# A change to a kernel

A Trainium2 kernel in Tile. Each change is traced through the code before it is run; then its result is given, and at the end why.

## The inputs

From the reference program:

~~~python
D_MODEL = 1024
BATCH = 1
SEQ = 256
DEPTH = 1
D_RNN = 1024
RNN_BLOCKS = 16
RNN_BW = D_RNN // RNN_BLOCKS
CONV_W = 4
LRU_C = 8.0
N_HEADS = 16
N_KV = 4
HEAD_DIM = 64
GROUP = N_HEADS // N_KV
WINDOW = 128
BLOCK_Q = 128
Q_DIM = N_HEADS * HEAD_DIM
KV_DIM = N_KV * HEAD_DIM
N_EXPERTS = 32
TOP_K = 4
D_FF = 1024
SWIGLU_LIMIT = 7.0
SWIGLU_ALPHA = 1.702
MOE_BLOCK = 128
EPS = 1e-6
SPLITS = (D_RNN, D_RNN, Q_DIM, KV_DIM, KV_DIM, D_MODEL, D_MODEL)
D_IN = sum(SPLITS)
kernel_name = "hybrid_rglru_swa_sink_moe_block"
_drawn_inputs = setup_inputs
def setup_inputs(seed: int = 0) -> dict:
    key = jax.random.key(seed)
    ks = jax.random.split(key, 24)
    f32 = jnp.float32
    L = DEPTH
    def nrm(k, shape, scale):
        return jax.random.normal(k, shape, f32) * scale
    def gain(k, shape):
        return 1.0 + 0.05 * jax.random.normal(k, shape, f32)
    u = jax.random.uniform(ks[12], (L, D_RNN), f32, 0.9, 0.999)
    sig = u ** (1.0 / LRU_C)
    rg_lambda = jnp.log(sig) - jnp.log1p(-sig)
    return {
        "x": nrm(ks[0], (BATCH, SEQ, D_MODEL), 1.0),
        "c": nrm(ks[1], (BATCH, D_MODEL), 1.0),
        "w_ada": nrm(ks[2], (L, D_MODEL, 6 * D_MODEL), 0.5 * D_MODEL ** -0.5),
        "b_ada": nrm(ks[3], (L, 6 * D_MODEL), 0.02),
        "norm_pre_mix": gain(ks[4], (L, D_MODEL)),
        "norm_post_mix": gain(ks[5], (L, D_MODEL)),
        "norm_pre_ffn": gain(ks[6], (L, D_MODEL)),
        "norm_post_ffn": gain(ks[7], (L, D_MODEL)),
        "w_in": nrm(ks[8], (L, D_MODEL, D_IN), D_MODEL ** -0.5),
        "b_in": nrm(ks[9], (L, D_IN), 0.02),
        "conv_w": nrm(ks[10], (L, CONV_W, D_RNN), CONV_W ** -0.5),
        "conv_b": nrm(ks[11], (L, D_RNN), 0.02),
        "rg_w_a": nrm(ks[13], (L, RNN_BLOCKS, RNN_BW, RNN_BW), RNN_BW ** -0.5),
        "rg_b_a": nrm(ks[14], (L, D_RNN), 0.02),
        "rg_w_x": nrm(ks[15], (L, RNN_BLOCKS, RNN_BW, RNN_BW), RNN_BW ** -0.5),
        "rg_b_x": nrm(ks[16], (L, D_RNN), 0.02),
        "rg_lambda": rg_lambda,
        "attn_sinks": nrm(ks[17], (L, N_HEADS), 0.5),
        "w_o_rnn": nrm(ks[18], (L, D_RNN, D_MODEL), D_RNN ** -0.5),
        "w_o_attn": nrm(ks[19], (L, Q_DIM, D_MODEL), Q_DIM ** -0.5),
        "w_out": nrm(ks[20], (L, D_MODEL, D_MODEL), D_MODEL ** -0.5),
        "router_w": nrm(ks[21], (L, D_MODEL, N_EXPERTS), D_MODEL ** -0.5),
        "router_b": nrm(ks[22], (L, N_EXPERTS), 0.01),
        "moe_w1": nrm(jax.random.fold_in(ks[23], 0), (L, N_EXPERTS, D_MODEL, 2 * D_FF), D_MODEL ** -0.5),
        "moe_b1": nrm(jax.random.fold_in(ks[23], 1), (L, N_EXPERTS, 2 * D_FF), 0.02),
        "moe_w2": nrm(jax.random.fold_in(ks[23], 2), (L, N_EXPERTS, D_FF, D_MODEL), D_FF ** -0.5),
        "moe_b2": nrm(jax.random.fold_in(ks[23], 3), (L, N_EXPERTS, D_MODEL), 0.02),
    }
def setup_inputs(seed=0):
    import zlib
    import numpy as np
    out = dict(_drawn_inputs(seed))
    spreads = {}
    factors = {'norm_post_ffn': 4.123,
     'rg_b_a': 8.0,
     'rg_b_x': 8.0,
     'attn_sinks': 4.331,
     'router_b': 3.359,
     'moe_b1': 8.0,
     'moe_b2': 8.0}
    for name, (base, spread) in spreads.items():
        noise = np.random.default_rng([zlib.crc32(name.encode()), seed]).standard_normal(out[name].shape)
        drawn = base * np.exp(spread * noise) if base else spread * noise
        out[name] = __import__('jax').numpy.asarray(drawn.astype(out[name].dtype))
    for name, factor in factors.items():
        out[name] = (out[name] * factor).astype(out[name].dtype)
    return out
~~~

## The kernel

This version passes the check below. Parts that the changes do not touch are left out, as marked.

~~~python
import math
from contextlib import ExitStack
import concourse.bass as bass
import concourse.tile as tile
from concourse import mybir
from concourse._compat import with_exitstack
F32 = mybir.dt.float32
I32 = mybir.dt.int32
AF = mybir.ActivationFunctionType
OP = mybir.AluOpType
AX = mybir.AxisListType
ENG = mybir.EngineType
P = 128
D = 1024
S = 256
KC = D // P
NH = 16
E = 32
CAP = 64
NR = S // CAP
# ... lines 21 to 23 left out
RING = 14
NEG = -1.0e30
BIG = 3.0e38
VEC = {}
_o = 0
for _n, _w in (("b_ada", 48), ("n_pre_mix", 8), ("n_post_mix", 8), ("n_pre_ffn", 8), ("n_post_ffn", 8),
               ("b_xr", 8), ("b_gr", 8), ("b_q", 8), ("b_k", 2), ("b_ga_r", 8), ("b_ga_a", 8),
               ("cw0", 8), ("cw1", 8), ("cw2", 8), ("cw3", 8), ("cb", 8), ("rba", 8), ("rbx", 8), ("lam", 8)):
    VEC[_n] = (_o, _w)
    _o += _w
NVEC = _o
# ... lines 35 to 41 stand in the diff
    big = ctx.enter_context(tc.tile_pool(name="big", bufs=1))
    ring = ctx.enter_context(tc.tile_pool(name="ring", bufs=RING))
    tmp = ctx.enter_context(tc.tile_pool(name="tmp", bufs=12))
    sm = ctx.enter_context(tc.tile_pool(name="sm", bufs=2))
    def wtile(src, shape):
        t = ring.tile([P] + list(shape), F32, name="w", tag="w")
        nc.sync.dma_start(out=t, in_=src)
# ... lines 49 to 92 stand in the diff
    ada = consts.tile([P, 48], F32, name="ada")
    def ada_tile(i, js):
        wt = wtile(w_ada[i], (2, D))
# ... lines 96 to 167 stand in the diff
    nc.vector.tensor_scalar(lt[:, 1], lt[:, 0], 2.0, None, op0=OP.add)
    nc.vector.reciprocal(lt[:, 1], lt[:, 1])
    nc.vector.tensor_tensor(lt[:, 0], lt[:, 0], lt[:, 1], op=OP.mult)
    nc.vector.tensor_tensor(lt[:, 1], lt[:, 0], lt[:, 0], op=OP.mult)
    nc.vector.tensor_scalar(lt[:, 2], lt[:, 1], 1.0 / 17, 1.0 / 15, op0=OP.mult, op1=OP.add)
    for n in (13, 11, 9, 7, 5, 3, 1):
        nc.vector.tensor_tensor(lt[:, 2], lt[:, 2], lt[:, 1], op=OP.mult)
        nc.vector.tensor_scalar(lt[:, 2], lt[:, 2], 1.0 / n, None, op0=OP.add)
    nc.vector.scalar_tensor_tensor(lt[:, 2], lt[:, 2], 2.0, lt[:, 0], op0=OP.mult, op1=OP.mult)
    nc.vector.tensor_scalar(lt[:, 3], v("lam"), -1.0, 0.0, op0=OP.mult, op1=OP.max)
# ... lines 178 to 222 stand in the diff
        qs = lambda half, g, blk: qT[half * 64:(half + 1) * 64, pr * 4 + g, blk * P:(blk + 1) * P]
        ks = lambda half, n: kT[half * 64:(half + 1) * 64, pr, 0:n]
        for blk, gs in ((0, (0, 1, 2, 3)), (1, (0, 1)), (1, (2, 3))):
            n = P * (blk + 1)
            nd = nd0 if blk == 0 else nd1
            bb = [bank((len(gs), n)) for _ in range(2)]
            for i, g in enumerate(gs):
                for half in range(2):
                    nc.tensor.matmul(bb[half][:, i], qs(half, g, blk), ks(half, n), start=True, stop=True)
            for half in range(2):
                t = t2((len(gs), n))
                for i, g in enumerate(gs):
                    nc.vector.scalar_tensor_tensor(t[:, i], nd[:, :n], slopes[pr * 8 + half * 4 + g], bb[half][:, i],
                                                   op0=OP.mult, op1=OP.add)
                nc.vector.tensor_reduce(mx[:, blk, half * 4 + gs[0]:half * 4 + gs[0] + len(gs)], t, axis=AX.X,
                                        op=OP.max)
                tiles[blk, half, gs[0]] = t
        skp = sink[:, pr * 8:pr * 8 + 8]
        nm = sm.tile([P, 2, 8], F32, name="nm")
        es = sm.tile([P, 2, 8], F32, name="es")
        den = sm.tile([P, 2, 8], F32, name="den")
        nc.vector.tensor_tensor(mx, mx, skp[:, None, :].to_broadcast([P, 2, 8]), op=OP.max)
        nc.vector.tensor_scalar(nm, mx, -1.0, None, op0=OP.mult)
        nc.vector.tensor_tensor(es, nm, skp[:, None, :].to_broadcast([P, 2, 8]), op=OP.add)
        nc.scalar.activation(es, es, AF.Exp)
        for (blk, half, g0), t in tiles.items():
            for i in range(t.shape[1]):
                h = half * 4 + g0 + i
                nc.scalar.activation(t[:, i], t[:, i], AF.Exp, bias=nm[:, blk, h:h + 1],
                                     accum_out=den[:, blk, h:h + 1])
        nc.vector.tensor_tensor(den, den, es, op=OP.add)
        nc.vector.reciprocal(den, den)
        for (blk, half, g0), t in tiles.items():
            ng, n = t.shape[1], t.shape[2]
            h = half * 4 + g0
            nc.gpsimd.tensor_tensor(t, t, den[:, blk, h:h + ng, None].to_broadcast([P, ng, n]), op=OP.mult)
        return tiles
    def apply(pr, tiles):
        for blk in range(2):
            o = bank((4, P))
            for kb in range(blk + 1):
                for half in range(2):
                    b = bank((4, P))
                    for g in range(4):
                        t = tiles[blk, half, 0 if blk == 0 else g // 2 * 2]
                        gi = g if blk == 0 else g % 2
                        nc.tensor.transpose(b[:, g], t[:, gi, kb * P:(kb + 1) * P], ident)
                    pT = t2((4, P))
                    if half == 0:
                        nc.scalar.activation(pT, b, AF.Copy)
                    else:
                        nc.vector.tensor_copy(pT, b)
                    kv = pr * 2 + half
# ... lines 276 to 412 stand in the diff
        pms = []
        for t in range(2):
            pm = t2((4, CAP), name="pm")
# ... lines 416 to 422 stand in the diff
                f = 2 * i + n
                for t in range(2):
                    nc.tensor.matmul(ps[:, n], ht[:, t, f * P:(f + 1) * P], pms[t].rearrange("p a b -> p (a b)"),
                                     start=t == 0, stop=t == 1)
            nc.scalar.activation(xg[:, 2 * i:2 * i + 2].rearrange("p f e s -> p f (e s)"), ps, AF.Copy)
        return xg
    def gather1(e, r):
        xg = t2((KC, CAP), name="xg1")
        ps = psum.tile([P, KC, CAP], F32, name="cb", tag="cb", bufs=2)
        pms = []
        for t in range(2):
            pm = t2((CAP,), name="pm")
            nc.vector.tensor_scalar(pm, iota[:, r * CAP:(r + 1) * CAP], pos[:, t, e:e + 1], None, op0=OP.is_equal)
# ... lines 436 to 441 left out
    def first(e, xk, w1t, aT):
# ... lines 443 to 445 left out
        for o, base in ((g, 0), (l, D)):
# ... lines 447 to 457 left out
        nc.scalar.activation(s, gl, AF.Sigmoid, scale=ALPHA)
# ... lines 459 to 461 left out
        ps = psum.tile([P, 4, P], F32, name="m", tag="m", bufs=1)
# ... lines 463 to 465 left out
    def second(e, r, aT, w2t):
        pg = t2((2, 2, CAP), name="pg")
        for t in range(2):
            nc.vector.tensor_scalar(pg[:, t], iota[:, None, r * CAP:(r + 1) * CAP].to_broadcast([P, 2, CAP]),
                                    pos[:, t, e:e + 1], gate[:, t, e:e + 1], op0=OP.is_equal, op1=OP.mult)
        ps = psum.tile([P, 2, P], F32, name="m", tag="m", bufs=1)
        for t in range(2):
            nc.tensor.transpose(ps[:, t], pg[:, t].rearrange("p a b -> p (a b)"), ident)
        G = t2((S,), name="G")
        nc.scalar.activation(G, ps.rearrange("p a b -> p (a b)"), AF.Copy)
        y = psum.tile([P, 512], F32, name="y", tag="y", bufs=1)
        for k in range(KC):
            lhs = aT[:, k % 4, (k // 4) * 64:(k // 4 + 1) * 64]
            for h in range(2):
                nc.tensor.matmul(y[h * 64:(h + 1) * 64], lhs, w2t[k // 2][:, k % 2, h * 512:(h + 1) * 512],
# ... lines 481 to 495 stand in the diff
        with tc.If(n > r * CAP):
            body(r)
            if r + 1 < NR:
                more(n, r + 1, body)
    xgs = {0: gather4(0)}
    for e in range(E):
        w1t = [wtile(w1[e, k], (2 * D,)) for k in range(KC)]
        w2t = [wtile(w2[e, k], (2, D)) for k in range(4)]
        n = nc.values_load(cnt[:, e:e + 1], engines=engines, min_val=0, max_val=S,
                           skip_runtime_bounds_check_because="a count of the tokens")
        aT = t2((4, P), name="aT")
# ... lines 507 to 513 stand in the diff
        more(n, 1, one)
        if e % 4 == 2 and e + 2 < E:
# ... lines 516 to 531 stand in the diff
    from concourse.bass_utils import run_bass_kernel_spmd
    a = {k: np.asarray(z)[0] if k != "c" else np.asarray(z) for k, z in inputs.items()}
    def cols(z):
        return z.reshape(-1, P).T
    heads = []
    for pr in range(2):
        for g in range(4):
            heads += [8 * pr + g, 8 * pr + 4 + g]
    perm = np.concatenate([np.arange(h * 64, h * 64 + 64) for h in heads])
    w_in, b_in = a["w_in"], a["b_in"]
    cut = np.cumsum([0, D, D, D, 256, 256, D, D])
# ... lines 543 to 545 left out
    def pairs(w):
        n = w.shape[1] // 256
        return w.reshape(KC, P, n, 2, P).transpose(2, 1, 3, 0, 4)
    ada_order = [j for k in range(8) for j in (k, 8 + k)] + list(range(16, 48))
    w_ada = a["w_ada"].T.reshape(48, P, D)[ada_order].reshape(24, 2, P, D).transpose(0, 2, 1, 3)
    vecs = np.concatenate([cols(z) for z in (
        a["b_ada"], a["norm_pre_mix"], a["norm_post_mix"], a["norm_pre_ffn"], a["norm_post_ffn"],
        bi[0], bi[1], bi[2], bi[3], bi[5], bi[6], a["conv_w"][0], a["conv_w"][1], a["conv_w"][2], a["conv_w"][3],
        a["conv_b"], a["rg_b_a"], a["rg_b_x"], a["rg_lambda"])], axis=1)
    rows = np.concatenate([bi[4], a["attn_sinks"], a["router_b"]])[None]
    bd = np.zeros((P, 2, KC, P), np.float32)
    for i, nme in enumerate(("rg_w_a", "rg_w_x")):
        z = a[nme]
        for j in range(16):
            s = (j % 2) * 64
# ... lines 561 to 566 stand in the diff
        "rows": rows,
        "w_ada": w_ada,
        "w_g1": np.concatenate([wi[0], wi[1]], axis=1).reshape(KC, P, 2048),
        "w_qk": np.concatenate([pairs(wi[3]), pairs(wi[2])], axis=0),
        "w_v": wi[4].reshape(KC, P, S).transpose(1, 0, 2),
        "w_gate": np.concatenate([pairs(wi[5]), pairs(wi[6])], axis=0),
# ... lines 573 to 579 stand in the diff
        "w2": a["moe_w2"].reshape(E, 4, 2, P, D).transpose(0, 1, 3, 2, 4),
        "b2": a["moe_b2"],
    }
# ... lines 583 to 591 stand in the diff
~~~

## The check

Each version is built for the chip and then run in the instruction-level simulator with its race detector on. The run must end, and the outputs must be finite and agree with the reference within bounds. A version can fail by a data race, a semaphore race, a deadlock, NaN or inf, wrong values, a read of memory that it has not written, or a refusal by the build. The simulator fills memory that was never written with NaN and refuses most reads of bytes that still belong to an earlier tile. Tile gives a tile its slot at its first write; tiles of one tag take their slots in the order in which the code first writes them, while other ready work may be reordered; a deadlock over slots is found when the kernel is built.

## Change 1, to the kernel above

~~~diff
--- before.py
+++ after.py
@@ -35,7 +35,7 @@
 ROWS = {"v": (0, 256), "sink": (256, 16), "rb": (272, 32)}
 NROW = 304
 @with_exitstack
-def tile_hybrid_block(ctx: ExitStack, tc: tile.TileContext, xT, c, vecs, rows, w_ada, w_g1, w_qk, w_v, w_gate,
+def tile_hybrid_block(ctx: ExitStack, tc: tile.TileContext, x_in, xT, c, vecs, rows, w_ada, w_g1, w_qk, w_v, w_gate,
                       w_bd, w_or, w_oa, w_o, w_router, w1, b1, w2, b2, out):
     nc = tc.nc
     consts = ctx.enter_context(tc.tile_pool(name="consts", bufs=1))
@@ -49,44 +49,27 @@
         return t
     def t2(shape=(512,), parts=P, name="t2"):
         return tmp.tile([parts] + list(shape), F32, name=name, tag="t2")
-    x = big.tile([P, KC, S], F32, name="x", tag="x")
-    nc.sync.dma_start(out=x, in_=xT)
     cb = ring.tile([P, D], F32, name="cb", tag="w")
     nc.scalar.dma_start(out=cb, in_=bass.AP(tensor=c.tensor, offset=c.offset, ap=[[0, P], [1, D]]))
+    x = big.tile([P, 2, D], F32, name="x", tag="x")
+    nc.sync.dma_start(out=x, in_=x_in)
     vec = consts.tile([P, NVEC], F32, name="vec")
     nc.scalar.dma_start(out=vec, in_=vecs)
-    row = consts.tile([P, NROW], F32, name="row")
-    nc.scalar.dma_start(out=row, in_=bass.AP(tensor=rows.tensor, offset=rows.offset, ap=[[0, P], [1, NROW]]))
-    rw = consts.tile([P, KC, E], F32, name="rw")
-    nc.scalar.dma_start(out=rw, in_=w_router)
     def v(name, j=None):
         o, w = VEC[name]
         return vec[:, o:o + w] if j is None else vec[:, o + j:o + j + 1]
-    iota = consts.tile([P, S], F32, name="iota")
-    nc.gpsimd.iota(iota, pattern=[[1, S]], base=0, channel_multiplier=0, allow_small_or_imprecise_dtypes=True)
-    kmq = t2((S,), name="kmq")
-    nc.gpsimd.iota(kmq, pattern=[[1, S]], base=-P, channel_multiplier=-1, allow_small_or_imprecise_dtypes=True)
     nd0 = consts.tile([P, P], F32, name="nd0")
     nc.gpsimd.iota(nd0, pattern=[[1, P]], base=0, channel_multiplier=-1, allow_small_or_imprecise_dtypes=True)
     ident = consts.tile([P, P], F32, name="ident")
     nc.vector.tensor_scalar(ident, nd0, 0.0, None, op0=OP.is_equal)
-    before = consts.tile([P, P], F32, name="before")
-    nc.vector.tensor_scalar(before, nd0, 0.0, None, op0=OP.is_gt)
     ones = consts.tile([P, P], F32, name="ones")
     nc.vector.memset(ones, 1.0)
     eps = consts.tile([P, 1], F32, name="eps")
     nc.vector.memset(eps, EPS)
-    nc.gpsimd.affine_select(out=nd0, in_=nd0, pattern=[[-1, P]], compare_op=OP.is_ge, fill=NEG, base=0,
-                            channel_multiplier=1)
-    nd1 = consts.tile([P, S], F32, name="nd1")
-    nc.gpsimd.affine_select(out=nd1, in_=kmq, pattern=[[-1, S]], compare_op=OP.is_ge, fill=NEG, base=P,
-                            channel_multiplier=1)
-    nc.gpsimd.affine_select(out=nd1, in_=nd1, pattern=[[1, S]], compare_op=OP.is_ge, fill=NEG, base=-1,
-                            channel_multiplier=-1)
-    psA = tc.tile_pool(name="psA", bufs=8, space=bass.MemoryType.PSUM)
+    psA = tc.tile_pool(name="psA", bufs=1, space=bass.MemoryType.PSUM)
     psum_a = psA.__enter__()
-    def bank(shape=(512,), parts=P):
-        return psum_a.tile([parts] + list(shape), F32, name="b", tag="b")
+    def bank(shape=(512,), parts=P, tag="a"):
+        return psum_a.tile([parts] + list(shape), F32, name="b" + tag, tag=tag, bufs={"p": 3, "a": 5}[tag])
     sc_ = ring.tile([P, D], F32, name="sc_", tag="w")
     nc.scalar.activation(sc_, cb, AF.Sigmoid)
     nc.vector.tensor_tensor(sc_, cb, sc_, op=OP.mult)
@@ -96,72 +79,60 @@
         for n, j in enumerate(js):
             nc.vector.scalar_tensor_tensor(wt[:, n], wt[:, n], 1.0, sc_, op0=OP.mult, op1=OP.mult,
                                            accum_out=ada[:, j:j + 1])
-    def ada_done(j0, n, plus_one=None):
-        s = slice(j0, j0 + n)
+    def ada_bias(j0, n):
         o, _ = VEC["b_ada"]
-        nc.vector.tensor_tensor(ada[:, s], ada[:, s], vec[:, o + j0:o + j0 + n], op=OP.add)
-    def rstd_of(sq):
-        ss = bank((S,))
-        for k in range(KC):
-            nc.tensor.matmul(ss, ones, sq(k), start=k == 0, stop=k == KC - 1)
-        r = t2((S,))
-        nc.scalar.activation(r, ss, AF.Sqrt, bias=eps, scale=1.0 / D)
-        r2 = t2((S,))
-        nc.vector.reciprocal(r2, r)
-        return r2
-    sq = [t2((2, S)) for _ in range(4)]
-    for i in range(4):
-        nc.scalar.activation(sq[i], x[:, 2 * i:2 * i + 2], AF.Square)
-    r1 = rstd_of(lambda k: sq[k // 2][:, k % 2])
+        nc.vector.tensor_tensor(ada[:, j0:j0 + n], ada[:, j0:j0 + n], vec[:, o + j0:o + j0 + n], op=OP.add)
+    def rstd(ss, n):
+        r = sm.tile([P, 2], F32, name="rs")
+        nc.scalar.activation(r[:, :n], ss, AF.Sqrt, bias=eps, scale=1.0 / D)
+        nc.vector.reciprocal(r[:, :n], r[:, :n])
+        return r
+    ssq = consts.tile([P, 2], F32, name="ssq")
+    for t in range(2):
+        j = ring.tile([P, D], F32, name="junk", tag="w")
+        nc.scalar.activation(j, x[:, t], AF.Square, accum_out=ssq[:, t:t + 1])
+    rt = rstd(ssq, 2)
+    rb = bank((S,), tag="p")
+    for t in range(2):
+        nc.tensor.transpose(rb[:, t * P:(t + 1) * P], rt[:, t:t + 1].to_broadcast([P, P]), ident)
+    r1 = t2((S,))
+    nc.vector.tensor_copy(r1, rb)
     hT = big.tile([P, KC, S], F32, name="hT", tag="h")
     am = consts.tile([P, KC], F32, name="am")
-    g1b = [bank() for _ in range(7)]
-    g1b.append(None)
+    g1b = [bank(tag="p") for _ in range(3)] + [bank(tag="a") for _ in range(5)]
     for k in range(KC):
         ada_tile(k, (k, 8 + k))
+        if k == 0:
+            nc.sync.dma_start(out=hT, in_=xT)
         for j in (k, 8 + k):
-            ada_done(j, 1)
+            ada_bias(j, 1)
         nc.vector.scalar_tensor_tensor(am[:, k:k + 1], ada[:, 8 + k:9 + k], 1.0, v("n_pre_mix", k),
                                        op0=OP.add, op1=OP.mult)
-        nc.vector.scalar_tensor_tensor(hT[:, k], x[:, k], am[:, k:k + 1], r1, op0=OP.mult, op1=OP.mult)
+        nc.vector.scalar_tensor_tensor(hT[:, k], hT[:, k], am[:, k:k + 1], r1, op0=OP.mult, op1=OP.mult)
         nc.vector.tensor_scalar(hT[:, k], hT[:, k], ada[:, k:k + 1], None, op0=OP.add)
         wt = wtile(w_g1[k], (2048,))
-        if g1b[7] is None:
-            g1b[7] = bank()
         for f in range(16):
             nc.tensor.matmul(g1b[f // 2][:, (f % 2) * S:(f % 2 + 1) * S], wt[:, f * P:(f + 1) * P], hT[:, k],
                              start=k == 0 and f % 2 == 0, stop=k == KC - 1, skip_group_check=True)
-    xr = big.tile([P, KC, S + 3], F32, name="xr", tag="A")
-    nc.vector.memset(xr[:, :, 0:3], 0.0)
-    gr = big.tile([P, KC, S], F32, name="gr", tag="gr")
-    for f in range(8):
-        nc.scalar.activation(xr[:, f, 3:], g1b[f // 2][:, (f % 2) * S:(f % 2 + 1) * S], AF.Identity,
-                             bias=v("b_xr", f))
-    for f in range(8):
-        nc.vector.tensor_scalar(gr[:, f], g1b[4 + f // 2][:, (f % 2) * S:(f % 2 + 1) * S], v("b_gr", f), None,
-                                op0=OP.add)
-    qT = big.tile([P, KC, S], F32, name="qT", tag="q")
-    kT = big.tile([P, 2, S], F32, name="kT", tag="k")
-    vv = big.tile([P, 2, S], F32, name="vv", tag="v")
-    def proj_pair(wt, rhs, evac):
-        b = bank((2, S))
-        for n in range(2):
-            for k in range(KC):
-                nc.tensor.matmul(b[:, n], wt[:, n, k], rhs[:, k], start=k == 0, stop=k == KC - 1)
-            evac(n, b[:, n])
-    def ev_k(n, ps):
-        nc.scalar.activation(kT[:, n], ps, AF.Identity, bias=v("b_k", n))
-    proj_pair(wtile(w_qk[0], (2, KC, P)), hT, ev_k)
-    for i in range(4):
-        def ev_q(n, ps, i=i):
-            nc.vector.tensor_scalar(qT[:, 2 * i + n], ps, v("b_q", 2 * i + n), 0.125, op0=OP.add, op1=OP.mult)
-        proj_pair(wtile(w_qk[1 + i], (2, KC, P)), hT, ev_q)
-    wt = wtile(w_v, (KC, S))
-    for t in range(2):
-        b = bank((S,))
-        for k in range(KC):
-            nc.tensor.matmul(b, hT[:, k, t * P:(t + 1) * P], wt[:, k], start=k == 0, stop=k == KC - 1)
-        nc.vector.tensor_tensor(vv[:, t], b, row[:, 0:256], op=OP.add)
+    row = consts.tile([P, NROW], F32, name="row")
+    nc.scalar.dma_start(out=row, in_=bass.AP(tensor=rows.tensor, offset=rows.offset, ap=[[0, P], [1, NROW]]))
+    rw = consts.tile([P, KC, E], F32, name="rw")
+    nc.scalar.dma_start(out=rw, in_=w_router)
+    wbd = ring.tile([P, 2, KC, P], F32, name="wbd", tag="w")
+    nc.scalar.dma_start(out=wbd, in_=w_bd)
+    before = consts.tile([P, P], F32, name="before")
+    nc.vector.tensor_scalar(before, nd0, 0.0, None, op0=OP.is_gt)
+    iota = consts.tile([P, S], F32, name="iota")
+    nc.gpsimd.iota(iota, pattern=[[1, S]], base=0, channel_multiplier=0, allow_small_or_imprecise_dtypes=True)
+    kmq = t2((S,), name="kmq")
+    nc.gpsimd.iota(kmq, pattern=[[1, S]], base=-P, channel_multiplier=-1, allow_small_or_imprecise_dtypes=True)
+    nc.gpsimd.affine_select(out=nd0, in_=nd0, pattern=[[-1, P]], compare_op=OP.is_ge, fill=NEG, base=0,
+                            channel_multiplier=1)
+    nd1 = consts.tile([P, S], F32, name="nd1")
+    nc.gpsimd.affine_select(out=nd1, in_=kmq, pattern=[[-1, S]], compare_op=OP.is_ge, fill=NEG, base=P,
+                            channel_multiplier=1)
+    nc.gpsimd.affine_select(out=nd1, in_=nd1, pattern=[[1, S]], compare_op=OP.is_ge, fill=NEG, base=-1,
+                            channel_multiplier=-1)
     lt = consts.tile([P, 5, 8], F32, name="lt")
     nc.scalar.activation(lt[:, 0], v("lam"), AF.Abs)
     nc.scalar.activation(lt[:, 0], lt[:, 0], AF.Exp, scale=-1.0)
@@ -178,45 +149,86 @@
     nc.vector.tensor_tensor(lt[:, 2], lt[:, 2], lt[:, 3], op=OP.add)
     nc.vector.tensor_scalar(lt[:, 3], lt[:, 2], -8.0, None, op0=OP.mult)
     nc.vector.tensor_scalar(lt[:, 4], lt[:, 2], 8.0, None, op0=OP.mult)
-    wbd = wtile(w_bd, (2, KC, P))
-    for u in range(4):
-        xc = t2((2, S))
-        ba, bx = bank((2, S)), bank((2, S))
-        r_, i_, a_, th = t2((2, S)), t2((2, S)), t2((2, S)), t2((2, S))
+    xr = big.tile([P, KC, S + 3], F32, name="xr", tag="A")
+    nc.vector.memset(xr[:, :, 0:3], 0.0)
+    gr = big.tile([P, KC, S], F32, name="gr", tag="gr")
+    for f in range(8):
+        nc.scalar.activation(xr[:, f, 3:], g1b[f // 2][:, (f % 2) * S:(f % 2 + 1) * S], AF.Identity,
+                             bias=v("b_xr", f))
+    for f in range(8):
+        nc.vector.tensor_scalar(gr[:, f], g1b[4 + f // 2][:, (f % 2) * S:(f % 2 + 1) * S], v("b_gr", f), None,
+                                op0=OP.add)
+    qT = big.tile([P, KC, S], F32, name="qT", tag="q")
+    kT = big.tile([P, 2, S], F32, name="kT", tag="k")
+    vv = big.tile([P, 2, S], F32, name="vv", tag="v")
+    def proj_pair(wt, rhs, evac):
+        b = bank((2, S), tag="p")
         for n in range(2):
-            f = 2 * u + n
-            nc.vector.tensor_scalar(xc[:, n], xr[:, f, 0:S], v("cw0", f), v("cb", f), op0=OP.mult, op1=OP.add)
-            for w in range(1, 4):
-                nc.vector.scalar_tensor_tensor(xc[:, n], xr[:, f, w:w + S], v(f"cw{w}", f), xc[:, n],
-                                               op0=OP.mult, op1=OP.add)
-            nc.tensor.matmul(ba[:, n], wbd[:, 0, f], xc[:, n], start=True, stop=True)
-            nc.tensor.matmul(bx[:, n], wbd[:, 1, f], xc[:, n], start=True, stop=True)
-        for n in range(2):
-            f = 2 * u + n
-            nc.scalar.activation(r_[:, n], ba[:, n], AF.Sigmoid, bias=v("rba", f))
-            nc.scalar.activation(i_[:, n], bx[:, n], AF.Sigmoid, bias=v("rbx", f))
-        for n in range(2):
-            f = 2 * u + n
-            nc.scalar.activation(a_[:, n], r_[:, n], AF.Exp, scale=lt[:, 3, f:f + 1])
-            nc.scalar.activation(th[:, n], r_[:, n], AF.Tanh, scale=lt[:, 4, f:f + 1])
-        nc.vector.tensor_tensor(r_, a_, a_, op=OP.mult)
-        nc.vector.scalar_tensor_tensor(th, r_, 1.0, th, op0=OP.add, op1=OP.mult)
-        nc.scalar.activation(th, th, AF.Sqrt)
-        nc.vector.memset(th[:, :, 0:1], 1.0)
-        nc.gpsimd.tensor_tensor(i_, xc, i_, op=OP.mult)
-        nc.vector.tensor_tensor(i_, i_, th, op=OP.mult)
-        for n in range(2):
-            nc.vector.tensor_tensor_scan(xc[:, n], a_[:, n], i_[:, n], 0.0, op0=OP.mult, op1=OP.add)
-        g = gr[:, 2 * u:2 * u + 2]
-        nc.scalar.activation(a_, g, AF.Square)
-        nc.vector.tensor_scalar(a_, a_, 0.044715, 1.0, op0=OP.mult, op1=OP.add)
-        nc.gpsimd.tensor_tensor(a_, a_, g, op=OP.mult)
-        nc.scalar.activation(a_, a_, AF.Sigmoid, scale=2.0 * math.sqrt(2.0 / math.pi))
-        nc.gpsimd.tensor_tensor(a_, a_, g, op=OP.mult)
-        nc.vector.tensor_tensor(g, a_, xc, op=OP.mult)
+            for k in range(KC):
+                nc.tensor.matmul(b[:, n], wt[:, n, k], rhs[:, k], start=k == 0, stop=k == KC - 1)
+            evac(n, b[:, n])
+    def proj_k():
+        def ev(n, ps):
+            nc.vector.tensor_scalar(kT[:, n], ps, v("b_k", n), None, op0=OP.add)
+        proj_pair(wtile(w_qk[0], (2, KC, P)), hT, ev)
+    def proj_q(i):
+        def ev(n, ps):
+            nc.vector.tensor_scalar(qT[:, 2 * i + n], ps, v("b_q", 2 * i + n), 0.125, op0=OP.add, op1=OP.mult)
+        proj_pair(wtile(w_qk[1 + i], (2, KC, P)), hT, ev)
+    def proj_v():
+        wt = wtile(w_v, (KC, S))
+        for t in range(2):
+            b = bank((S,), tag="p")
+            for k in range(KC):
+                nc.tensor.matmul(b, hT[:, k, t * P:(t + 1) * P], wt[:, k], start=k == 0, stop=k == KC - 1)
+            nc.vector.tensor_tensor(vv[:, t], b, row[:, 0:256], op=OP.add)
+    def rnn_half(hf):
+        us = (2 * hf, 2 * hf + 1)
+        T = {}
+        for u in us:
+            xc, r_, i_, a_ = [t2((2, S)) for _ in range(4)]
+            T[u] = xc, r_, i_, a_
+            ba, bx = bank((2, S)), bank((2, S))
+            for n in range(2):
+                f = 2 * u + n
+                nc.vector.tensor_scalar(xc[:, n], xr[:, f, 0:S], v("cw0", f), v("cb", f), op0=OP.mult, op1=OP.add)
+                for w in range(1, 4):
+                    nc.vector.scalar_tensor_tensor(xc[:, n], xr[:, f, w:w + S], v(f"cw{w}", f), xc[:, n],
+                                                   op0=OP.mult, op1=OP.add)
+                nc.tensor.matmul(ba[:, n], wbd[:, 0, f], xc[:, n], start=True, stop=True)
+                nc.tensor.matmul(bx[:, n], wbd[:, 1, f], xc[:, n], start=True, stop=True)
+            for n in range(2):
+                f = 2 * u + n
+                nc.scalar.activation(r_[:, n], ba[:, n], AF.Sigmoid, bias=v("rba", f))
+                nc.scalar.activation(i_[:, n], bx[:, n], AF.Sigmoid, bias=v("rbx", f))
+            nc.gpsimd.tensor_tensor(i_, xc, i_, op=OP.mult)
+            g = gr[:, 2 * u:2 * u + 2]
+            z = t2((2, S))
+            nc.vector.tensor_tensor(z, g, g, op=OP.mult)
+            nc.vector.tensor_scalar(z, z, 0.044715, 1.0, op0=OP.mult, op1=OP.add)
+            nc.gpsimd.tensor_tensor(z, z, g, op=OP.mult)
+            nc.scalar.activation(z, z, AF.Sigmoid, scale=2.0 * math.sqrt(2.0 / math.pi))
+            nc.gpsimd.tensor_tensor(g, z, g, op=OP.mult)
+        for u in us:
+            xc, r_, i_, a_ = T[u]
+            for n in range(2):
+                f = 2 * u + n
+                nc.scalar.activation(a_[:, n], r_[:, n], AF.Exp, scale=lt[:, 3, f:f + 1])
+                nc.scalar.activation(r_[:, n], r_[:, n], AF.Tanh, scale=lt[:, 4, f:f + 1])
+            z = t2((2, S))
+            nc.vector.tensor_tensor(z, a_, a_, op=OP.mult)
+            nc.vector.scalar_tensor_tensor(r_, z, 1.0, r_, op0=OP.add, op1=OP.mult)
+        for u in us:
+            xc, r_, i_, a_ = T[u]
+            nc.scalar.activation(r_, r_, AF.Sqrt)
+            nc.vector.memset(r_[:, :, 0:1], 1.0)
+            nc.vector.tensor_tensor(i_, i_, r_, op=OP.mult)
+            for n in range(2):
+                nc.vector.tensor_tensor_scan(xc[:, n], a_[:, n], i_[:, n], 0.0, op0=OP.mult, op1=OP.add)
+            g = gr[:, 2 * u:2 * u + 2]
+            nc.vector.tensor_tensor(g, g, xc, op=OP.mult)
     slopes = [2.0 ** (-8.0 * (h + 1) / NH) for h in range(NH)]
     sink = row[:, 256:272]
-    att = {}
     def scores(pr):
         tiles = {}
         mx = sm.tile([P, 2, 8], F32, name="mx")
@@ -276,137 +288,156 @@
                     nc.tensor.matmul(o[half * 64:(half + 1) * 64], vv[:, kb, kv * 64:(kv + 1) * 64], pT,
                                      start=kb == 0, stop=kb == blk)
             nc.scalar.activation(qT[:, pr * 4:pr * 4 + 4, blk * P:(blk + 1) * P], o, AF.Copy)
-    for pr in range(2):
-        apply(pr, scores(pr))
-    sga = big.tile([P, KC, S], F32, name="sga", tag="A")
-    sgr = big.tile([P, KC, S], F32, name="sgr", tag="sgr")
-    for i in range(8):
-        dst, bn = (sgr, "b_ga_r") if i < 4 else (sga, "b_ga_a")
-        def ev_g(n, ps, i=i, dst=dst, bn=bn):
+    mgate = {}
+    def proj_gate(i):
+        if i % 4 == 0:
+            mgate[i // 4] = big.tile([P, KC, S], F32, name="mgate", tag="A" if i >= 4 else "sgr")
+        dst, bn = mgate[i // 4], "b_ga_a" if i >= 4 else "b_ga_r"
+        def ev(n, ps):
             f = 2 * (i % 4) + n
-            nc.scalar.activation(dst[:, f], ps, AF.Sigmoid, bias=v(bn, f))
-        proj_pair(wtile(w_gate[i], (2, KC, P)), hT, ev_g)
-    for i in range(8, 24):
-        ada_tile(i, (2 * i, 2 * i + 1))
-    ada_done(16, 32)
+            nc.vector.tensor_scalar(dst[:, f], ps, v(bn, f), None, op0=OP.add)
+        proj_pair(wtile(w_gate[i], (2, KC, P)), hT, ev)
+    proj_k()
+    proj_q(0)
+    proj_q(1)
+    rnn_half(0)
+    att0 = scores(0)
+    proj_q(2)
+    proj_q(3)
+    proj_v()
+    rnn_half(1)
+    for i in range(4):
+        proj_gate(i)
+    apply(0, att0)
+    att1 = scores(1)
+    for i in range(4, 8):
+        proj_gate(i)
+    apply(1, att1)
+    for m in mgate.values():
+        for i in range(2):
+            nc.scalar.activation(m[:, 4 * i:4 * i + 4], m[:, 4 * i:4 * i + 4], AF.Sigmoid)
+    mg = big.tile([P, KC, S], F32, name="mg", tag="h")
+    def mixed(i):
+        m = mg[:, 2 * i:2 * i + 2]
+        t = t2((2, S))
+        for n_, (w, src, g) in enumerate(((w_or, gr, mgate[0]), (w_oa, qT, mgate[1]))):
+            b = bank((2, S), tag="p")
+            wt = wtile(w[i], (2, KC, P))
+            for n in range(2):
+                for k in range(KC):
+                    nc.tensor.matmul(b[:, n], wt[:, n, k], src[:, k], start=k == 0, stop=k == KC - 1)
+            nc.vector.tensor_tensor(t if n_ else m, g[:, 2 * i:2 * i + 2], b, op=OP.mult)
+        nc.gpsimd.tensor_tensor(m, m, t, op=OP.add)
+    for i in range(4):
+        mixed(i)
+        for j in range(8 + 4 * i, 12 + 4 * i):
+            ada_tile(j, (2 * j, 2 * j + 1))
+    ada_bias(16, 32)
     gm = consts.tile([P, KC], F32, name="gm")
     nc.vector.tensor_tensor(gm, ada[:, 16:24], v("n_post_mix"), op=OP.mult)
     a2 = consts.tile([P, KC], F32, name="a2")
     nc.vector.scalar_tensor_tensor(a2, ada[:, 32:40], 1.0, v("n_pre_ffn"), op0=OP.add, op1=OP.mult)
     gf = consts.tile([P, KC], F32, name="gf")
     nc.vector.tensor_tensor(gf, ada[:, 40:48], v("n_post_ffn"), op=OP.mult)
-    mg = big.tile([P, KC, S], F32, name="mg", tag="h")
-    for i in range(4):
-        wr, wa = wtile(w_or[i], (2, KC, P)), wtile(w_oa[i], (2, KC, P))
-        m = mg[:, 2 * i:2 * i + 2]
-        t = t2((2, S))
-        br, ba = bank((2, S)), bank((2, S))
-        for n in range(2):
-            for k in range(KC):
-                nc.tensor.matmul(br[:, n], wr[:, n, k], gr[:, k], start=k == 0, stop=k == KC - 1)
-        for n in range(2):
-            for k in range(KC):
-                nc.tensor.matmul(ba[:, n], wa[:, n, k], qT[:, k], start=k == 0, stop=k == KC - 1)
-        nc.vector.tensor_tensor(m, sgr[:, 2 * i:2 * i + 2], br, op=OP.mult)
-        nc.vector.tensor_tensor(t, sga[:, 2 * i:2 * i + 2], ba, op=OP.mult)
-        nc.vector.tensor_tensor(m, m, t, op=OP.add)
-    mixb = []
-    ss = bank((S,))
-    for i in range(4):
-        b = bank((2, S))
-        wt = wtile(w_o[i], (2, KC, P))
-        for n in range(2):
-            for k in range(KC):
-                nc.tensor.matmul(b[:, n], wt[:, n, k], mg[:, k], start=k == 0, stop=k == KC - 1)
-        mixb.append(b)
-        q_ = t2((2, S))
-        nc.scalar.activation(q_, b, AF.Square)
-        for n in range(2):
-            nc.tensor.matmul(ss, ones, q_[:, n], start=i == 0 and n == 0, stop=i == 3 and n == 1)
-    def rstd(ss):
-        r = t2((S,))
-        nc.scalar.activation(r, ss, AF.Sqrt, bias=eps, scale=1.0 / D)
-        r2 = t2((S,))
-        nc.vector.reciprocal(r2, r)
-        return r2
-    rm = rstd(ss)
-    ss = bank((S,))
-    for k in range(KC):
-        t = t2((S,))
-        nc.vector.scalar_tensor_tensor(t, mixb[k // 2][:, k % 2], gm[:, k:k + 1], rm, op0=OP.mult, op1=OP.mult)
-        nc.gpsimd.tensor_tensor(x[:, k], x[:, k], t, op=OP.add)
-        q_ = t2((S,))
-        nc.scalar.activation(q_, x[:, k], AF.Square)
-        nc.tensor.matmul(ss, ones, q_, start=k == 0, stop=k == KC - 1)
-    r3 = rstd(ss)
-    h2 = big.tile([P, KC, S], F32, name="h2", tag="A")
-    for k in range(KC):
-        nc.vector.scalar_tensor_tensor(h2[:, k], x[:, k], a2[:, k:k + 1], r3, op0=OP.mult, op1=OP.mult)
-        nc.vector.tensor_scalar(h2[:, k], h2[:, k], ada[:, 24 + k:25 + k], None, op0=OP.add)
-    lb = bank((2, E))
-    for t in range(2):
-        for k in range(KC):
-            nc.tensor.matmul(lb[:, t], h2[:, k, t * P:(t + 1) * P], rw[:, k], start=k == 0, stop=k == KC - 1)
-    ht = big.tile([P, 2, D], F32, name="ht", tag="h")
-    for t in range(2):
+    def spread(dst, col, get):
         for i in range(2):
-            b = bank()
+            b = get()
             for n in range(4):
-                nc.tensor.transpose(b[:, n * P:(n + 1) * P], h2[:, 4 * i + n, t * P:(t + 1) * P], ident)
-            if i == 0:
-                nc.scalar.activation(ht[:, t, i * 512:(i + 1) * 512], b, AF.Copy)
-            else:
-                nc.vector.tensor_copy(ht[:, t, i * 512:(i + 1) * 512], b)
+                k = 4 * i + n
+                nc.tensor.transpose(b[:, n * P:(n + 1) * P], col[:, k:k + 1].to_broadcast([P, P]), ident)
+            nc.scalar.activation(dst(i), b, AF.Copy)
+    wo = [wtile(w_o[i], (2, D)) for i in range(4)]
+    rws = big.tile([P, 2, D], F32, name="rws", tag="gr")
+    spread(lambda i: rws[:, 0, i * 512:(i + 1) * 512], gm, bank)
+    spread(lambda i: rws[:, 1, i * 512:(i + 1) * 512], a2, bank)
+    sh2 = [t2(name="sh2") for _ in range(2)]
+    spread(lambda i: sh2[i], ada[:, 24:32], bank)
+    b2s = [t2(parts=E, name="b2s") for _ in range(2)]
+    for i in range(2):
+        nc.scalar.dma_start(out=b2s[i], in_=b2[:, i * 512:(i + 1) * 512])
+    b1s = big.tile([E, 2 * D], F32, name="b1s", tag="sgr")
+    nc.scalar.dma_start(out=b1s, in_=b1)
+    ht = big.tile([P, 2, D], F32, name="ht", tag="q")
+    h2T = big.tile([P, 2, KC, P], F32, name="h2T", tag="A")
+    ff = big.tile([P, 2, D], F32, name="ff", tag="h")
     lg = consts.tile([P, 2, E + 4], F32, name="lg")
     nc.vector.memset(lg[:, :, E:], -BIG)
-    nc.vector.tensor_tensor(lg[:, :, :E], lb, row[:, None, 272:304].to_broadcast([P, 2, E]), op=OP.add)
     top = consts.tile([P, 2, 8], F32, name="top")
     mk = consts.tile([P, 2, E + 4], F32, name="mk")
     nv = consts.tile([P, 2], F32, name="nv")
     gate = consts.tile([P, 2, E], F32, name="gate")
+    mask = consts.tile([P, 2, E], F32, name="mask")
+    pos = consts.tile([P, 2, E], F32, name="pos")
     den = consts.tile([P, 2], F32, name="den_g")
-    for t in range(2):
+    sums = consts.tile([P, 2, 4], F32, name="sums")
+    cnt = consts.tile([1, E], I32, name="cnt")
+    mixb = {}
+    def w_out(t, h):
+        b = mixb[t, h] = bank(tag="a")
+        for k in range(KC):
+            nc.tensor.matmul(b, mg[:, k, t * P:(t + 1) * P], wo[k // 2][:, k % 2, h * 512:(h + 1) * 512],
+                             start=k == 0, stop=k == KC - 1)
+        j = t2()
+        nc.scalar.activation(j, b, AF.Square, accum_out=sums[:, t, h:h + 1])
+    def after(t):
+        nc.vector.tensor_tensor(sums[:, t, 0:1], sums[:, t, 0:1], sums[:, t, 1:2], op=OP.add)
+        r = rstd(sums[:, t, 0:1], 1)
+        for h in range(2):
+            s = slice(h * 512, (h + 1) * 512)
+            m = t2()
+            nc.vector.scalar_tensor_tensor(m, mixb[t, h], r[:, 0:1], rws[:, 0, s], op0=OP.mult, op1=OP.mult)
+            nc.vector.tensor_tensor(x[:, t, s], x[:, t, s], m, op=OP.add)
+            nc.scalar.activation(m, x[:, t, s], AF.Square, accum_out=sums[:, t, 2 + h:3 + h])
+        nc.vector.tensor_tensor(sums[:, t, 2:3], sums[:, t, 2:3], sums[:, t, 3:4], op=OP.add)
+        r = rstd(sums[:, t, 2:3], 1)
+        lb = bank((E,), tag="p")
+        for h in range(2):
+            s = slice(h * 512, (h + 1) * 512)
+            nc.vector.scalar_tensor_tensor(ht[:, t, s], x[:, t, s], r[:, 0:1], rws[:, 1, s], op0=OP.mult, op1=OP.mult)
+            nc.vector.tensor_tensor(ht[:, t, s], ht[:, t, s], sh2[h], op=OP.add)
+            b = bank((4, P), tag="p")
+            for n in range(4):
+                nc.tensor.transpose(b[:, n], ht[:, t, (4 * h + n) * P:(4 * h + n + 1) * P], ident)
+            nc.scalar.activation(h2T[:, t, 4 * h:4 * h + 4], b, AF.Copy)
+            for k in range(4 * h, 4 * h + 4):
+                nc.tensor.matmul(lb, h2T[:, t, k], rw[:, k], start=k == 0, stop=k == KC - 1)
+        nc.vector.tensor_tensor(lg[:, t, :E], lb, row[:, 272:304], op=OP.add)
         nc.vector.max(out=top[:, t], in_=lg[:, t, :E])
-    nc.vector.memset(top[:, :, 4:8], -BIG)
-    nc.vector.tensor_scalar(nv, top[:, :, 0], -1.0, None, op0=OP.mult)
-    for t in range(2):
+        nc.vector.tensor_scalar(nv[:, t:t + 1], top[:, t, 0:1], -1.0, None, op0=OP.mult)
+        nc.vector.memset(top[:, t, 4:8], -BIG)
         nc.vector.match_replace(out=mk[:, t], in_to_replace=top[:, t], in_values=lg[:, t], imm_value=BIG)
+        nc.vector.tensor_scalar(mask[:, t], mk[:, t, :E], 1.0e38, None, op0=OP.is_ge)
+        pb = bank((E,), tag="p")
+        nc.tensor.matmul(pb, before, mask[:, t], start=True, stop=t == 0)
+        if t:
+            nc.tensor.matmul(pb, ones, mask[:, 0], start=False, stop=True)
+        nc.vector.scalar_tensor_tensor(pos[:, t], pb, 1.0, mask[:, t], op0=OP.add, op1=OP.mult)
+        nc.vector.tensor_scalar(pos[:, t], pos[:, t], -1.0, None, op0=OP.add)
         nc.scalar.activation(gate[:, t], lg[:, t, :E], AF.Exp, bias=nv[:, t:t + 1])
-    mask = consts.tile([P, 2, E], F32, name="mask")
-    nc.vector.tensor_scalar(mask, mk[:, :, :E], 1.0e38, None, op0=OP.is_ge)
-    for t in range(2):
         nc.vector.scalar_tensor_tensor(gate[:, t], gate[:, t], 1.0, mask[:, t], op0=OP.mult, op1=OP.mult,
                                        accum_out=den[:, t:t + 1])
-    nc.vector.reciprocal(den, den)
+        nc.vector.reciprocal(den[:, t:t + 1], den[:, t:t + 1])
+        nc.vector.tensor_scalar(gate[:, t], gate[:, t], den[:, t:t + 1], None, op0=OP.mult)
+    w_out(0, 0)
+    w_out(0, 1)
+    w_out(1, 0)
+    w_out(1, 1)
+    after(0)
+    after(1)
+    pb = bank((E,), 1, tag="p")
     for t in range(2):
-        nc.vector.tensor_scalar(gate[:, t], gate[:, t], den[:, t:t + 1], None, op0=OP.mult)
-    pb = bank((3, E))
-    nc.tensor.matmul(pb[:, 0], before, mask[:, 0], start=True, stop=True)
-    nc.tensor.matmul(pb[:, 1], before, mask[:, 1], start=True, stop=False)
-    nc.tensor.matmul(pb[:, 1], ones, mask[:, 0], start=False, stop=True)
-    nc.tensor.matmul(pb[:, 2], ones, mask[:, 0], start=True, stop=False)
-    nc.tensor.matmul(pb[:, 2], ones, mask[:, 1], start=False, stop=True)
-    cnt = consts.tile([1, E], I32, name="cnt")
-    nc.vector.tensor_copy(cnt, pb[0:1, 2])
-    pos = consts.tile([P, 2, E], F32, name="pos")
-    nc.vector.scalar_tensor_tensor(pos, pb[:, 0:2], 1.0, mask, op0=OP.add, op1=OP.mult)
-    nc.vector.tensor_scalar(pos, pos, -1.0, None, op0=OP.add)
-    b2s = ring.tile([E, D], F32, name="b2s", tag="w")
-    nc.scalar.dma_start(out=b2s, in_=b2)
-    b1s = big.tile([E, 2 * D], F32, name="b1s", tag="q")
-    nc.scalar.dma_start(out=b1s, in_=b1)
-    gb = bank((S,), E)
+        nc.tensor.matmul(pb, ones[:, 0:1], mask[:, t], start=t == 0, stop=t == 1)
+    nc.vector.tensor_copy(cnt, pb)
+    gb = bank((S,), E, tag="p")
     for t in range(2):
         nc.tensor.transpose(gb[:, t * P:(t + 1) * P], gate[:, t], ident)
     gT = t2((S,), E)
     nc.vector.tensor_copy(gT, gb)
-    ff = big.tile([P, KC, S], F32, name="ff", tag="gr")
-    for i in range(4):
-        b = bank((2, S))
-        for n in range(2):
-            f = 2 * i + n
-            nc.tensor.matmul(b[:, n], b2s[:, f * P:(f + 1) * P], gT, start=True, stop=True)
-        nc.scalar.activation(ff[:, 2 * i:2 * i + 2], b, AF.Copy)
+    for t in range(2):
+        for h in range(2):
+            b = bank(tag="a")
+            nc.tensor.matmul(b, gT[:, t * P:(t + 1) * P], b2s[h], start=True, stop=True)
+            nc.scalar.activation(ff[:, t, h * 512:(h + 1) * 512], b, AF.Copy)
     psA.__exit__(None, None, None)
     psum = ctx.enter_context(tc.tile_pool(name="psB", bufs=1, space=bass.MemoryType.PSUM))
     def gather4(b):
@@ -416,7 +447,7 @@
             nc.vector.tensor_tensor(pm, iota[:, None, 0:CAP].to_broadcast([P, 4, CAP]),
                                     pos[:, t, 4 * b:4 * b + 4, None].to_broadcast([P, 4, CAP]), op=OP.is_equal)
             pms.append(pm)
-        xg = big.tile([P, KC, 4, CAP], F32, name="xg", tag="sgr" if b % 2 else "A")
+        xg = big.tile([P, KC, 4, CAP], F32, name="xg", tag="A" if b % 2 else "gr")
         for i in range(4):
             ps = psum.tile([P, 2, 4 * CAP], F32, name="cb", tag="cb", bufs=2)
             for n in range(2):
@@ -481,15 +512,13 @@
                                  start=k == 0, stop=k == KC - 1)
         ys = t2(name="ys")
         nc.scalar.activation(ys, y, AF.Copy)
-        for i in range(2):
-            bb = [psum.tile([P, 2, S], F32, name="cb", tag="cb", bufs=2) for _ in range(2)]
-            for n in range(2):
-                for h in range(2):
-                    f = 2 * i + n
-                    nc.tensor.matmul(bb[h][:, n], ys[h * 64:(h + 1) * 64, f * P:(f + 1) * P],
-                                     G[h * 64:(h + 1) * 64], start=True, stop=True)
+        for t in range(2):
+            bb = [psum.tile([P, 512], F32, name="cb", tag="cb", bufs=2) for _ in range(2)]
             for h in range(2):
-                d = ff[:, 4 * h + 2 * i:4 * h + 2 * i + 2]
+                nc.tensor.matmul(bb[h], G[h * 64:(h + 1) * 64, t * P:(t + 1) * P], ys[h * 64:(h + 1) * 64],
+                                 start=True, stop=True)
+            for h in range(2):
+                d = ff[:, t, h * 512:(h + 1) * 512]
                 nc.vector.tensor_tensor(d, d, bb[h], op=OP.add)
     engines = [ENG.PE, ENG.Activation, ENG.DVE]
     def more(n, r, body):
@@ -507,7 +536,7 @@
         xcur = xgs[e // 4]
         first(e, lambda k: xcur[:, k, e % 4], w1t, aT)
         if e == 0:
-            held = {r: consts.tile([P, 4, P], F32, name=f"aT{r}") for r in range(1, NR)}
+            held = {r: big.tile([P, 4, P], F32, name=f"aT{r}", tag={1: "k", 2: "v"}.get(r, "aT3")) for r in range(1, NR)}
         def one(r):
             x1 = gather1(e, r)
             first(e, lambda k: x1[:, k], w1t, held[r])
@@ -516,16 +545,20 @@
             xgs[e // 4 + 1] = gather4(e // 4 + 1)
         second(e, 0, aT, w2t)
         more(n, 1, lambda r: second(e, r, held[r], w2t))
-    ss = psum.tile([P, S], F32, name="y", tag="y", bufs=1)
-    for k in range(KC):
-        q_ = t2((S,))
-        nc.scalar.activation(q_, ff[:, k], AF.Square)
-        nc.tensor.matmul(ss, ones, q_, start=k == 0, stop=k == KC - 1)
-    rf = rstd(ss)
-    for k in range(KC):
-        nc.vector.scalar_tensor_tensor(ff[:, k], ff[:, k], gf[:, k:k + 1], rf, op0=OP.mult, op1=OP.mult)
-        nc.vector.tensor_tensor(ff[:, k], ff[:, k], x[:, k], op=OP.add)
-        nc.sync.dma_start(out=out[:, k], in_=ff[:, k])
+    gfr = [t2(name="gfr") for _ in range(2)]
+    spread(lambda i: gfr[i], gf, lambda: psum.tile([P, 512], F32, name="m", tag="m", bufs=1))
+    for t in range(2):
+        for h in range(2):
+            j = t2()
+            nc.scalar.activation(j, ff[:, t, h * 512:(h + 1) * 512], AF.Square, accum_out=sums[:, t, h:h + 1])
+        nc.vector.tensor_tensor(sums[:, t, 0:1], sums[:, t, 0:1], sums[:, t, 1:2], op=OP.add)
+        r = rstd(sums[:, t, 0:1], 1)
+        for h in range(2):
+            s = slice(h * 512, (h + 1) * 512)
+            o = t2()
+            nc.vector.scalar_tensor_tensor(o, ff[:, t, s], r[:, 0:1], gfr[h], op0=OP.mult, op1=OP.mult)
+            nc.vector.tensor_tensor(o, o, x[:, t, s], op=OP.add)
+            nc.sync.dma_start(out=out[t * P:(t + 1) * P, s], in_=o)
 def kernel(**inputs):
     import numpy as np
     import concourse.bacc as bacc
@@ -561,6 +594,7 @@
             bd[s:s + 64, i, j // 2, s:s + 64] = z[j]
     halves = lambda z: np.concatenate([z[..., 0::2], z[..., 1::2]], axis=-1)
     arrays = {
+        "x": a["x"].reshape(2, P, D).transpose(1, 0, 2),
         "xT": a["x"].T.reshape(KC, P, S).transpose(1, 0, 2),
         "c": a["c"],
         "vecs": vecs,
@@ -573,7 +607,7 @@
         "w_bd": bd,
         "w_or": pairs(a["w_o_rnn"]),
         "w_oa": pairs(a["w_o_attn"][perm]),
-        "w_o": pairs(a["w_out"]),
+        "w_o": a["w_out"].reshape(4, 2, P, D).transpose(0, 2, 1, 3),
         "w_router": a["router_w"].reshape(KC, P, E).transpose(1, 0, 2),
         "w1": halves(a["moe_w1"]).reshape(E, KC, P, 2 * D),
         "b1": halves(a["moe_b1"]),
@@ -583,9 +617,8 @@
     arrays = {f"in_{k}_dram": np.ascontiguousarray(z) for k, z in arrays.items()}
     nc = bacc.Bacc("TRN2", target_bir_lowering=False, num_devices=1)
     args = [nc.dram_tensor(k, z.shape, F32, kind="ExternalInput").ap() for k, z in arrays.items()]
-    args.append(nc.dram_tensor("out_0_dram", (P, KC, S), F32, kind="ExternalOutput").ap())
+    args.append(nc.dram_tensor("out_0_dram", (S, D), F32, kind="ExternalOutput").ap())
     with tile.TileContext(nc) as tc:
         tile_hybrid_block(tc, *args)
     r = run_bass_kernel_spmd(nc, [arrays], core_ids=[0])
-    o = r.results[0]["out_0_dram"]
-    return np.ascontiguousarray(o.transpose(1, 0, 2).reshape(D, S).T)[None]
+    return r.results[0]["out_0_dram"][None]
~~~

### Trace

1. The diff, hunk by hunk.
 - Signature: adds `x_in`, and `arrays` gains "x" in front of "xT", in the same position.
 - Prologue: `x` becomes token-major `[P, 2, D]`. `row`, `rw`, `before`, `iota`, `nd1` and `wbd` move later. The PSUM pool becomes two tags, "p" (3) and "a" (5).
 - First norm: sums of squares go through `accum_out` into `ssq`, then broadcast transposes into `rb` and `r1`. `hT` is loaded from `xT` and scaled in place.
 - `g1b`: 3 banks of "p" and 5 of "a".
 - Projections become functions. The recurrence becomes `rnn_half(hf)`, covering two `u` values in three passes, with tiles of tag "t2".
 - New order: k, q0, q1, `rnn_half(0)`, `scores(0)`, q2, q3, v, `rnn_half(1)`, gates 0-3, `apply(0)`, `scores(1)`, gates 4-7, `apply(1)`.
 - Output projection and tail become token-major (`rws`, `sh2`, `ff`, `sums`).
 - MoE: `xg` tags become "A"/"gr"; `held` moves to tags "k", "v", "aT3"; `second` swaps its operands.
 - Host: `w_o` layout and output shape change.

2. PSUM count. `{"p": 3, "a": 5}` gives 8 banks of 2 KiB, which is the whole of PSUM by the Trainium skill's "PSUM — Partial Sum Buffer". `rb` takes a "p" slot before `g1b` does; its only reader is `tensor_copy(r1, rb)`, which needs no g1 matmul. The third "p" bank of `g1b` is therefore available. All eight g1 banks are evacuated into `xr` and `gr` before `proj_k()` writes a "p" bank. Closed by the evacuation loops over `g1b[f // 2]` and `g1b[4 + f // 2]`.

3. `start=k == 0 and f % 2 == 0` on g1. With f=0 the start clears the bank's bits; f=1, at columns 256-511, finds its bits clear and overwrites. At k=1 both halves accumulate. The same skill page gives this as a working idiom for disjoint columns.

4. First norm. `ssq[:, t]` is a per-token sum over 1024 features. `rt[:, t:t+1].to_broadcast([P, P])` transposed puts each token's value on all 128 output partitions at column t*128+token. `hT` has features on partitions and tokens on the free axis, so `r1` matches. The DMA into `hT` is issued at k == 0, before the first `hT[:, k]` read. Values agree.

5. Moved constants. `row` is first read in `proj_v`, `wbd` in `rnn_half`, `nd0` in `scores`, `before` in `after`. `before` reads `nd0` ahead of the in-place `affine_select`, in code order. Each has a writer ahead of its reader.

6. "t2" slots in `rnn_half(0)`. The pool is `bufs=12`, and a tile takes its slot at its first write. `xc, r_, i_, a_` are named together, but `a_` is first written by `AF.Exp` in the second pass. First-write order is therefore xc, r_, i_, z for u=0; xc, r_, i_, z for u=1; then a_, z for u=0; a_, z for u=1. `xc`, `r_` and `i_` of both `u` stay live until the third pass. The peak is 6 + a0 + a1 + one z = 9, or 10 with both z overlapping. This fits 12.

7. "t2" slots in `scores(0)`. The list `((0, (0,1,2,3)), (1, (0,1)), (1, (2,3)))` over two halves makes 2 + 2 + 2 = 6 tiles, returned in `att0`. Their last readers are the transposes in `apply(0, att0)`. Tiles of `rnn_half(0)` finish on their own, so the six get slots.

8. `rnn_half(1)` stands between `scores(0)` and `apply(0, att0)`. Does its demand fit beside the six? Running it by hand:
 - u=2, first pass: xc, r_, i_ bring the total to 9. z makes 10, and it is released after `nc.gpsimd.tensor_tensor(g, z, g, op=OP.mult)`.
 - u=3, first pass: xc, r_, i_ bring the total to 6 + 3 + 3 = 12.
 - u=3's `z = t2((2, S))`, first written by `nc.vector.tensor_tensor(z, g, g, op=OP.mult)`, needs a thirteenth slot.
 
9. Could a slot free without that z? `xc`, `r_`, `i_` of u=2 are released only in the third pass: `i_` and `r_` at the product and scan, `xc` at `nc.vector.tensor_tensor(g, g, xc, op=OP.mult)`. That pass needs `a_`, whose first write follows this z in the tag's order. So none of the six rnn tiles goes.

10. Could `apply(0)` run ahead and free an `att0` tile? Its first group of transposes reads `tiles[0, 0, 0]` into a PSUM `b` and needs no "t2" slot. If scheduled early, that one tile is released, leaving 5 + 6 + z = 12. Then z ends and `a_` of u=2 takes its slot: 12 again. The second-pass `z` for u=2 (`nc.vector.tensor_tensor(z, a_, a_, op=OP.mult)`) needs another.
 The next releasable tile would be `tiles[0, 1, 0]`. Its transposes go to a second `b` of tag "a", first written after `o` in code order. `o` is first written by the matmul that reads `pT`, and `pT` is a "t2" tile whose first write comes after all of `rnn_half(1)`'s. So that bank cannot be taken early. `r_` of u=2 waits on z, the third pass waits on `r_`, `pT` waits on its turn, and the remaining five `att0` tiles wait on `pT`. The circle is closed even with the most favourable reordering.

11. Correction check on step 7's count: the z and `a_` of the first half are gone by then and `kmq`, `r1` have finished readers, so nothing else occupies slots; the excess comes wholly from 6 + 7. The projections and `proj_v` take "p" banks and "w" tiles, no "t2". The limit of 12 is in the unchanged line `tmp = ctx.enter_context(tc.tile_pool(name="tmp", bufs=12))`.

12. Remaining places, briefly. `after(t)` keeps `lb` plus rotating `b` within 3 "p" banks. `mixb` holds 4 of the 5 "a" banks, and `spread` has finished with its own. `ff` on tag "h" follows `mg`'s last readers in `w_out`; `rws` on "gr" follows `mixed`; `xg` for b=0 takes "gr" after `rws`. `sums` and `lg` slices are written before being read. In `second`, the operands G (slots by tokens) and ys (slots by features) give tokens by features, matching `ff[:, t]`. The GpSimd operands are all SBUF tiles. Each of these closes.

13. Forecast. The slot circle of steps 8-10 does not depend on timing: thirteen simultaneous tiles are wanted from twelve, and the single early release only moves the block to the second-pass z. The slot allocation at build should report the deadlock before any simulation starts. No operand in the printed hunks points to an earlier refusal.

Verdict before the run: it deadlocks (chance of passing: 4 in 100).

### Result

The version deadlocked.

~~~text
DeadlockException: Deadlock detected!
Tile b1s_1430 (needed by I-1431, InstDMACopy from kernel.py::359) is waiting for a slot of tag 'sgr' of pool 'big' (bufs=1); all of that tag's slots are held by mgate_779.
Tile t2_757 (needed by I-758, InstTensorTensor from kernel.py::219) is waiting for a slot of tag 't2' (without tag= or offset=, a tile's tag is its name) of pool 'tmp' (bufs=12); all of that tag's slots are held by t2_566, t2_578, t2_582, t2_592, t2_596, t2_695, t2_696, t2_697, t2_698, t2_724, t2_725, t2_726.
Tile w_1659 (needed by I-1660, InstDMACopy from kernel.py::48) is waiting for a slot of tag 'w' (without tag= or offset=, a tile's tag is its name) of pool 'ring' (bufs=14); all of that tag's slots are held by w_1142, w_1162, w_1200, w_1220, w_1258, w_1278, w_1316, w_1336, w_1379, w_1381, w_1383, w_1385, w_1655, w_1657.
If the tiles on a line above must be live at the same time, raise bufs= for their tag or give some of them another tag.
  line 621, in kernel: with tile.TileContext(nc) as tc:
~~~

## Trying a fix

Step 10 found it: the needed `t2_757` is the second-pass `z` of u=2. Its twelve holders are five `att0` tiles (566-596), four of u=2 (695-698) and three of u=3 (724-726). The `sgr` and `w` lines follow from that block. `apply(0, att0)` must precede `rnn_half(1)`.

~~~diff
--- before.py
+++ after.py
@@ -306,8 +306,8 @@
     proj_q(3)
     proj_v()
+    apply(0, att0)
     rnn_half(1)
     for i in range(4):
         proj_gate(i)
-    apply(0, att0)
     att1 = scores(1)
     for i in range(4, 8):
~~~

`apply(0, att0)` needs only `scores(0)` and `proj_v`, both already written. Its `pT` tiles now precede the recurrence in `t2`'s order, so all six score tiles can go; `rnn_half(1)` then peaks at nine or ten of twelve. SBUF and PSUM totals stay the same. `scores(1)` and `apply(1)` have only gate projections between them. The remaining risk is a later fault hidden by the build stop, such as `held` on reused tags inside `If`. Chance of passing: 77 in 100.

The patched version passed the check.

The pass confirms that the block is gone and that no later fault shows in the check; the patched version was not run on a chip. The patch cures the fault by letting `apply` release the score tiles first. It gives up the planned place of `apply(0, att0)` after `rnn_half(1)` and gates 0-3. "must precede" is too strong: enough further "t2" slots, if SBUF has room, would also break the circle. The "nine or ten" counts only the second-pass `z` tiles; with the first-pass ones `rnn_half(1)` writes eight tiles and four `z`, twelve in all, so by itself it fits however its `z` tiles overlap.

## Why change 1 failed

First writes of one tag follow code order over a fixed number of slots, by the checker's description. So a block standing between the producer and the consumer of tiles must fit beside them, or those tiles must be released without the block.

In the earlier kernel `apply(pr, scores(pr))` followed the recurrence, whose first writes therefore came ahead of the score tiles'. The recurrence could end without a slot that the scores held.

On a chip. The build stops while the instructions are being ordered, so no program exists and nothing reaches a chip.

The trace in hindsight. Steps 7 to 10 decided it. Step 8's block at the first-pass z holds only without an early release. Step 10 supplies that release and moves the block to the second-pass z, which the message bears out.

Some details off the deciding path are false. Step 1 lists `wbd` among the loads that move later, but the diff moves it earlier, from behind the projections and the `lt` lines to just after the g1 loop. Step 5 says that `row` is first read in `proj_v`, but `scores(0)`, called before `proj_v()`, reads it first through `sink`. It also puts the first read of `nd0` in `scores`, but `ident` reads it in the prologue. In each case the writer still stands ahead of the reader, so step 5's conclusion holds. Step 2's order, all eight g1 banks evacuated before `proj_k()` writes a "p" bank, is only that of the code: the new bank waits for one "p" slot, not for the "a" banks of `g1b`. That wait is enough for step 2's conclusion.

The places closed briefly in step 12 were not reached by the failing run; in the patched version they passed the check.

To carry over. When a change moves a block between the producer and the consumer of tiles in one tag, add the tiles held across the gap to that block's own peak, in first-write order, and check whether any early release frees enough slots for every later first write.
